# A change to a kernel

A Trainium2 kernel in Tile for eight cores. Each change is traced through the code before it is run; then its result is given, and at the end why.

## The inputs

From the reference program:

~~~python
D_MODEL = 1024
BATCH = 1
SEQ = 2048
DEPTH = 1
CHUNK = 64
POOL_WIDTH = D_MODEL // 2
POOL_GROUPS = 4
POOL_GROUP_DIM = POOL_WIDTH // POOL_GROUPS
POOL_WINDOWS = (2, 4, 8, 16)
CONV_WIDTH = D_MODEL // 2
CONV_K = 31
D_FF = 4 * D_MODEL
IN_COLS = POOL_WIDTH + 2 * CONV_WIDTH + 2 * D_MODEL
EPS = 1e-6
kernel_name = "hybrid_pool_conformer_conv_gated_block"
_drawn_inputs = setup_float32
def setup_float32(seed: int = 0) -> dict:
    key = jax.random.key(0)
    ks = jax.random.split(key, 20)
    L, D = DEPTH, D_MODEL
    nrm = lambda k, shape, fan_in: jax.random.normal(k, shape, jnp.float32) * (fan_in ** -0.5)
    gain = lambda k, shape: 1.0 + 0.05 * jax.random.normal(k, shape, jnp.float32)
    return {
        "x": jax.random.normal(ks[0], (BATCH, SEQ, D), jnp.float32),
        "norm_mix_pre": gain(ks[1], (L, D)),
        "w_in": nrm(ks[2], (L, D, IN_COLS), D),
        "pool_w": nrm(ks[3], (L, POOL_GROUPS, POOL_GROUP_DIM, POOL_GROUP_DIM), POOL_GROUP_DIM),
        "pool_scale": gain(ks[4], (L, POOL_WIDTH)),
        "w_pool_out": nrm(ks[5], (L, POOL_WIDTH, D), POOL_WIDTH),
        "conv_w": nrm(ks[6], (L, CONV_K, CONV_WIDTH), CONV_K),
        "conv_b": 0.02 * jax.random.normal(ks[7], (L, CONV_WIDTH), jnp.float32),
        "conv_ln_g": gain(ks[8], (L, CONV_WIDTH)),
        "conv_ln_b": 0.02 * jax.random.normal(ks[9], (L, CONV_WIDTH), jnp.float32),
        "w_conv_out": nrm(ks[10], (L, CONV_WIDTH, D), CONV_WIDTH),
        "w_o": nrm(ks[11], (L, D, D), D),
        "norm_mix_post": gain(ks[12], (L, D)),
        "norm_mlp_pre": gain(ks[13], (L, D)),
        "w_up": nrm(ks[14], (L, D, D_FF), D),
        "w_down": nrm(ks[15], (L, D_FF, D), D_FF),
        "norm_mlp_post": gain(ks[16], (L, D)),
    }
def setup_float32(seed=0):
    import zlib
    import numpy as np
    out = dict(_drawn_inputs(seed))
    spreads = {}
    factors = {'conv_b': 3.583, 'conv_ln_b': 6.818}
    for name, (base, spread) in spreads.items():
        noise = np.random.default_rng([zlib.crc32(name.encode()), seed]).standard_normal(out[name].shape)
        drawn = base * np.exp(spread * noise) if base else spread * noise
        out[name] = __import__('jax').numpy.asarray(drawn.astype(out[name].dtype))
    for name, factor in factors.items():
        out[name] = (out[name] * factor).astype(out[name].dtype)
    return out
def setup_inputs():
    return {k: jnp.asarray(v).astype(jnp.bfloat16) for k, v in setup_float32(0).items()}
~~~

## The kernel

This version passes the check below.

~~~python
import contextlib
import numpy as np
import concourse.bass as bass
from concourse import mybir
from concourse.libnrt import PhysicalAddress, get_dma_mask_from_physical, logical_to_physical_core_id
BF = mybir.dt.bfloat16
F32 = mybir.dt.float32
ACT = mybir.ActivationFunctionType
ALU = mybir.AluOpType
D = 1024
S = 2048
R = 256
H = 32
HU = 16
RH = R + H
RU = R + HU
EPS = 1e-6
KB = 1024
VW = 280
def input_shard_spec():
    return {"x": (None, ("core_a", "core_b", "hbm"), None)}
def _consts():
    t = np.zeros((8, 128, 64), np.float32)
    for c in range(8):
        for g, w in enumerate((2, 4, 8, 16)):
            for i in range(16):
                t[c, :, g * 16 + i] = 1.0 / min(c * R + i + 1, w)
    return t
def _sums():
    p = np.arange(128)
    return (p[:, None] % 32 == p[None, :] % 32).astype(np.float32)
def kernel(tc, ins, outs):
    nc = tc.nc
    out = outs[0]
    x = ins["x"]
    pid_a = nc.scalar.partition_id()
    cst_d = nc.inline_tensor(_consts(), name="cst_tab")
    sum_d = nc.inline_tensor(_sums(), name="sum_tab")
    with contextlib.ExitStack() as ctx:
        cp = ctx.enter_context(tc.sbuf_pool(name="cp", bufs=1))
        sp = ctx.enter_context(tc.sbuf_pool(name="sp", bufs=2))
        E0 = 136 * KB
        SL = [8 * KB * i for i in range(13)]
        G0 = 104 * KB
        offs = {}
        def at(name, shape, dt_, off):
            offs[name] = off
            return cp.tile(shape, dt_, name=name, tag=name, offset=off)
        eoff = [E0]
        def seq(name, shape, dt_):
            n = mybir.dt.size(dt_)
            for d_ in shape[1:]:
                n *= d_
            t = at(name, shape, dt_, eoff[0])
            eoff[0] += (n + 31) // 32 * 32
            return t
        ps = ctx.enter_context(tc.psum_pool(name="ps", bufs=4))
        pn = ctx.enter_context(tc.psum_pool(name="pn", bufs=4))
        def pst(name, dt_=F32):
            return ps.tile([128, 512], dt_, name=name, tag="mm")
        def nat(name):
            return pn.tile([128, 512], F32, name=name, tag="nat")
        xa = seq("xa", [128, 2, D], BF)
        cst = seq("cst", [128, 64], F32)
        idf = seq("idf", [128, 128], F32)
        idb = seq("idb", [128, 128], BF)
        g1r = seq("g1r", [8, 128], BF)
        for i in range(2):
            for h in (0, 512):
                nc.sync.dma_start(out=xa[:, i, h:h + 512], in_=x[0, 128 * i:128 * i + 128, h:h + 512])
        vrow = seq("vrow", [64, 128], BF)
        nc.gpsimd.dma_start(out=g1r[:], in_=ins["norm_mix_pre"][0, :].rearrange("(r p) -> r p", p=128))
        nc.scalar.preload_act_table(ACT.Sigmoid)
        nc.gpsimd.memset(idb[:], 1.0)
        nc.gpsimd.affine_select(idb[:], idb[:], [[1, 128]], ALU.is_equal, 0.0, base=0, channel_multiplier=-1)
        nc.gpsimd.dma_start(out=vrow[16:32, :], in_=ins["conv_w"][0, 27:31, :].rearrange("k (r p) -> (k r) p", p=128))
        cwr = seq("cwr", [112, 4, 32], BF)
        w_in = ins["w_in"][0, :, :].rearrange("(k p) n -> p k n", p=128)
        def after(inst, prev):
            tc.add_manual_dep(inst.ins, prev.ins.name, mybir.DependencyInfo(mybir.DependencyClass.NoSync, mybir.DependencyReason.DATA), reason="order")
            return inst
        chain = []
        def big(t_ap, src, depth=2):
            d = nc.sync.dma_start(out=t_ap, in_=src)
            if len(chain) >= depth:
                tc.add_manual_dep(d.ins, chain[-depth], mybir.DependencyInfo(mybir.DependencyClass.Sync, mybir.DependencyReason.DATA), reason="load depth")
            chain.append(d.ins.name)
        def wload(src, k, n, nm, off, depth=2):
            t = at(nm, [128, k, n], BF, off)
            big(t[:], src, depth)
            return t
        wglu = []
        for c, cuts in ((1, (0, 1, 2, 4, 6, 8)), (0, (0, 2, 4, 6, 8))):
            t = at(f"wglu{c}", [128, 8, 512], BF, SL[c])
            for k0, k1 in zip(cuts, cuts[1:]):
                big(t[:, k0:k1, :], w_in[:, k0:k1, 512 + c * 512:1024 + c * 512], 6)
            wglu.append(t)
        wgate, wa = wglu
        cw = ins["conv_w"]
        for j in range(4):
            nc.sync.dma_start(out=cwr[:, j, :], in_=cw[0, j:28:4, :].rearrange("q (G c) -> q G c", c=32))
        wpool = at("wpool", [128, 8, 512], BF, SL[2])
        for h in range(2):
            big(wpool[:, :, 256 * h:256 * h + 256], w_in[:, :, 256 * h:256 * h + 256], 5)
        for nm, r0, n in (("pool_scale", 0, 4), ("conv_b", 4, 4), ("conv_ln_g", 8, 4), ("conv_ln_b", 12, 4)):
            nc.sync.dma_start(out=vrow[r0:r0 + n, :], in_=ins[nm][0, :].rearrange("(r p) -> r p", p=128))
        nc.sync.dma_start(out=vrow[32:64, :], in_=ins["norm_mlp_pre"][0:1, :].rearrange("o (r p) -> o r p", p=128).to_broadcast([4, 8, 128]))
        wg = [wload(w_in[:, :, 1536 + 512 * i: 1536 + 512 * (i + 1)], 8, 512, f"wg{i}", SL[3 + i], 3 - i) for i in range(2)]
        wg += [wload(w_in[:, :, 1536 + 512 * i: 1536 + 512 * (i + 1)], 8, 512, f"wg{i}", SL[3 + i]) for i in range(2, 4)]
        pw = seq("pw", [128, 4, 128], BF)
        nc.sync.dma_start(out=pw[:], in_=ins["pool_w"][0, :, :, :].rearrange("g c d -> c g d"))
        wpo = wload(ins["w_pool_out"][0, :, :].rearrange("(k p) n -> p k n", p=128), 4, 1024, "wpo", SL[7])
        wco = wload(ins["w_conv_out"][0, :, :].rearrange("(k p) n -> p k n", p=128), 4, 1024, "wco", SL[8])
        w_o = ins["w_o"][0, :, :].rearrange("(k p) n -> p k n", p=128)
        wo = [wload(w_o[:, 4 * i:4 * i + 4, :], 4, 1024, f"wo{i}", SL[9 + i]) for i in range(2)]
        w_up = ins["w_up"][0, :, :].rearrange("(k p) n -> p k n", p=128)
        def load_up(i):
            return wload(w_up[:, :, 512 * i:512 * (i + 1)], 8, 512, f"wup{i}", SL[(11, 0, 1, 2, 3, 4, 12, 5)[i]])
        wup = [load_up(0)]
        ones = seq("ones", [128, 128], BF)
        nc.vector.memset(ones[:], 1.0)
        F32R = mybir.dt.float32r
        mhalf = seq("mhalf", [128, 2], F32)
        nc.vector.memset(mhalf[:], -0.5)
        epst = seq("epst", [128, 1], F32)
        nc.vector.memset(epst[:], EPS)
        warm = at("warm", [128, 512], BF, SL[12])
        nc.vector.memset(warm[:], 0.0)
        ones32 = at("ones32", [128, 128], F32, SL[12] + KB)
        nc.vector.memset(ones32[:], 1.0)
        nc.vector.tensor_copy(idf[:], idb[:])
        eye = seq("eye", [128, 32], F32)
        nc.vector.tensor_tensor(eye[:], idf[:, 0:32], idf[:, 32:64], ALU.add)
        for b in (2, 3):
            leye = nc.vector.tensor_tensor(eye[:], eye[:], idf[:, 32 * b:32 * b + 32], ALU.add)
        hv = seq("hv", [128, 4, H], BF)
        hu = seq("hu", [128, 4, HU], F32)
        nc.vector.memset(hv[:], 0.0)
        nc.vector.memset(hu[:], 0.0)
        ROWS = ((0, 64), (64, 64), (128, 64), (192, 32), (224, 32))
        NG = len(ROWS)
        WID = [D * n // 128 for _, n in ROWS]
        goff = [128 * r0 for r0, _ in ROWS]
        everys = [at(f"every{i}", [128, 8, WID[i]], BF, G0 + goff[i]) for i in range(NG)]
        cc = ctx.enter_context(tc.collective(replica_groups=[list(range(8))], shared_outs=[t[:] for t in (hv, hu, *everys)], sems=2 + NG - 2 + 4))
        def arms(engines):
            for arm in tc.SwitchCoreId(engines, n=256):
                rank = arm.logical % 8
                base = arm.logical - rank
                phys = [logical_to_physical_core_id(base + r, arm.node_id_4) for r in range(8)]
                yield arm, rank, phys
        def send(arm, phys, rank, to, dst, src, sem):
            pa = PhysicalAddress.from_phys(phys[to], node_id=arm.node_id_4)
            cc.remote_dma(dst, src, remote_sem=sem, pid=pa.pnc, routing_id=pa.rid, dma_engine_mask=get_dma_mask_from_physical(phys[rank], phys[to]))
        def count(phys, frm, to):
            return get_dma_mask_from_physical(phys[frm], phys[to]).bit_count()
        pw0 = pst("pwarm")
        for i in range(4):
            nc.tensor.matmul(pw0[:], lhsT=ones[:], rhs=warm[:], start=True, stop=True)
        def pow_half(dst, src, w):
            return nc.gpsimd.tensor_tensor(dst, src, mhalf[:src.shape[0], :w], ALU.pow)
        def small(nm):
            return sp.tile([128, 1], F32, name=nm, tag=nm)
        def mean_sq(sa, sb, nm, prev=None):
            ms = small(nm)
            f_ = nc.vector.tensor_scalar(sa[:], sa[:], 1.0 / D, EPS, ALU.mult, ALU.add)
            if prev:
                after(f_, prev)
            nc.vector.tensor_scalar(ms[:], sb[:], 1.0 / D, sa[:], ALU.mult, ALU.add)
            rs = sp.tile([128, 1], F32, name=nm + "r", tag=nm + "r")
            pow_half(rs[:], ms[:], 1)
            return rs
        F32R = mybir.dt.float32r
        hT = seq("hT", [128, 8, R], BF)
        offM = eoff[0]
        eoff[0] += 4608
        offV = eoff[0]
        eoff[0] += 16 * KB + 1280
        jk = [at(f"jk{i}", [128, D], BF, offV + 2 * KB * i) for i in range(4)]
        g1T = seq("g1T", [128, 8], F32)
        sx = [[small(f"sx{i}{h}") for h in range(2)] for i in range(2)]
        def sumsq(i, dv=None, ac=None):
            d = nc.vector.tensor_tensor_reduce(jk[2 * i][:, :512], xa[:, i, :512], xa[:, i, :512], 1.0, 0.0, ALU.mult, ALU.add, sx[i][0][:])
            a = nc.scalar.activation(jk[2 * i + 1][:, :512], xa[:, i, 512:], ACT.Square, accum_out=sx[i][1][:])
            after(d, dv)
            if ac:
                after(a, ac)
        def rdiag(i):
            rs = mean_sq(sx[i][0], sx[i][1], f"n1{i}", dv)
            nc.vector.tensor_scalar(dfx[:, 128 * i:128 * i + 128], idf[:], rs[:], None, ALU.mult)
        sumsq(0, leye)
        pTs = [pn.tile([128, 2, R], BF, name="pT", tag="nat") for _ in range(4)]
        for i in range(2):
            for k in (0, 2, 1, 3, 4, 6, 5, 7):
                xt = nc.tensor.transpose(pTs[2 * (k // 4) + k % 2][:, k // 2 % 2, 128 * i:128 * i + 128], xa[:, i, k * 128:(k + 1) * 128], idb[:])
                if i == 1 and k == 2:
                    ptg = pst("ptg", BF)
                    after(nc.tensor.transpose(ptg[:, :8], g1r[:], idb[:8, :8]), xt)
                    nc.vector.tensor_copy(g1T[:], ptg[:, :8])
        for k in range(0, 8, 2):
            dv = nc.vector.tensor_scalar(hT[:, k, :], pTs[2 * (k // 4)][:, k // 2 % 2, :], g1T[:, k:k + 1], None, ALU.mult)
            ac = nc.scalar.activation(hT[:, k + 1, :], pTs[2 * (k // 4) + 1][:, k // 2 % 2, :], ACT.Copy, scale=g1T[:, k + 1:k + 2])
        sumsq(1, dv, ac)
        dfx = sp.tile([128, R], F32, name="dfx", tag="dfx", bufs=1)
        rdiag(0)
        rdiag(1)
        def mm(p, w, rhs, nk):
            for k in range(nk):
                nc.tensor.matmul(p, lhsT=w(k), rhs=rhs(k), start=(k == 0), stop=(k == nk - 1))
        v = seq("v", [128, 4, RH], BF)
        vs = seq("vs", [128, 4, R], BF)
        bc1 = seq("bc1", [128, R], F32)
        def scaled(p):
            t = sp.tile([128, R], F32, name="rl", tag="f1k", bufs=5)
            nc.vector.tensor_tensor(t[:], p[:, :R], bc1[:], ALU.mult)
            return t
        pgs = [pst("pg") for _ in range(4)]
        for k in range(8):
            for ct in range(4):
                lg = nc.tensor.matmul(pgs[ct][:, :R], lhsT=wgate[:, k, ct * 128:ct * 128 + 128], rhs=hT[:, k, :], start=(k == 0), stop=(k == 7))
        pas = {}
        def glu_a(cs, ks):
            for k in ks:
                for c_ in cs:
                    if k == 0:
                        pas[c_] = nat("pa")
                    m_ = nc.tensor.matmul(pas[c_][:, :R], lhsT=wa[:, k, c_ * 128:c_ * 128 + 128], rhs=hT[:, k, :], start=(k == 0), stop=(k == 7))
            return m_
        lg = glu_a(range(4), range(0, 1))
        pbx = pgs[3][:, R:]
        after(nc.tensor.matmul(pbx, lhsT=ones32[:].bitcast(F32R), rhs=dfx[:].bitcast(F32R), start=True, stop=True), lg)
        nc.scalar.copy(bc1[:], pbx[:, :R])
        hTn = at("hTn", [128, 8, R], BF, SL[1])
        for k in range(8):
            nc.gpsimd.tensor_tensor(hTn[:, k, :], hT[:, k, :], bc1[:], ALU.mult)
        sgs = []
        for ct in range(4):
            sg = sp.tile([128, R], BF, name="sg", tag="bh", bufs=4)
            lsg = nc.scalar.activation(sg[:], scaled(pgs[ct])[:], ACT.Sigmoid)
            sgs.append(sg)
        glu_a(range(4), range(1, 4))
        glu_a((0, 1), range(4, 8))
        for ct in range(4):
            if ct == 2:
                glu_a((2, 3), range(4, 8))
            pa = pas[ct]
            nc.vector.tensor_tensor(v[:, ct, H:], scaled(pa)[:], sgs[ct][:], ALU.mult)
            if ct == 2:
                pt = pst("pt", BF)
                nc.tensor.transpose(pt[:, 128:240], cwr[:].rearrange("p j c -> p (j c)"), idb[:112, :112])
                wq = seq("wq", [128, 112], BF)
                nc.vector.tensor_copy(wq[:], pt[:, 128:240])
                wst = at("wst", [128, 112, 32], BF, SL[12])
                for h in range(4):
                    hs = slice(28 * h, 28 * h + 28)
                    nc.gpsimd.tensor_tensor(wst[:, hs, :], eye[:, None, :].to_broadcast([128, 28, 32]),
                                            wq[:, hs, None].to_broadcast([128, 28, 32]), ALU.mult)
        V = at("V", [128, 4, 4, VW], BF, offV)
        offs["ups"] = offV
        sga = at("sga", [128, 8, R], BF, offV + 9088)
        sgb = at("sgb", [128, 8, R], BF, offV + 9088 + 4 * KB)
        after(nc.scalar.dma_start(out=cst[:], in_=cst_d[bass.ds(pid_a, 1), :, :].rearrange("o p f -> (o p) f")), lsg)
        vsd = seq("vsd", [128, 4, H], BF)
        nc.vector.tensor_copy(vsd[:], v[:, :, R:])
        for arm, rank, phys in arms([mybir.EngineType.Pool]):
            if rank < 7:
                send(arm, phys, rank, rank + 1, hv[:], vsd[:], cc.sems[0])
            else:
                cc.wait_entry_barrier(synchronizes=[hv[:]])
            if rank > 0:
                cc.wait_inc(cc.sems[0], count(phys, rank - 1, rank), acquire=[hv[:]])
        us, lus = [], []
        usd = seq("usd", [128, 4, HU], F32)
        for g in range(4):
            pu = pst("pu")
            mm(pu[:, :R], lambda k: wpool[:, k, g * 128:(g + 1) * 128], lambda k: hT[:, k, :], 8)
            u = at(f"u{g}", [128, RU], F32, offM + 1152 * g)
            lu = nc.vector.tensor_tensor(u[:, HU:], pu[:, :R], bc1[:], ALU.mult)
            nc.scalar.copy(usd[:, g, :], u[:, RU - HU:])
            us.append(u)
            lus.append(lu)
        vT = seq("vT", [128, 64], F32)
        vTb = seq("vTb", [128, 64], BF)
        def vtrans(b, prev):
            b = slice(b, b + 32)
            for i in range(0, 128, 32):
                prev = after(nc.vector.transpose(vTb[i:i + 32, b], vrow[b, i:i + 32]), prev)
            return nc.vector.tensor_copy(vT[:, b], vTb[:, b])
        vtrans(0, lus[2])
        cx = at("cx", [128, 4, R], F32, SL[0])
        for ct in range(4):
            nc.vector.tensor_scalar(cx[:, ct, :], v[:, ct, H:], vT[:, 28 + ct:29 + ct], vT[:, 4 + ct:5 + ct], ALU.mult, ALU.add)
            for sh in (1, 2):
                w_ = vT[:, 28 - 4 * sh + ct:29 - 4 * sh + ct]
                lcx = nc.vector.scalar_tensor_tensor(cx[:, ct, sh:], v[:, ct, H:RH - sh], w_, cx[:, ct, sh:], ALU.mult, ALU.add)
        for arm, rank, phys in arms([mybir.EngineType.Pool]):
            if rank < 7:
                send(arm, phys, rank, rank + 1, hu[:], usd[:], cc.sems[1])
            if rank > 0:
                cc.wait_inc(cc.sems[1], count(phys, rank - 1, rank), acquire=[hu[:]])
        def replicas(g, js):
            for j in js:
                replicas.last = nc.vector.tensor_copy(V[32 * j:32 * j + 32, g, :, :], v[32 * g:32 * g + 32, :, 2 + j:2 + j + VW])
        pooled = seq("pooled", [128, 4, R], BF)
        mixed = seq("mixed", [128, 4, R], BF)
        vcb = seq("vcb", [128, 4, R], BF)
        vsq = seq("vsq", [128, 4, R], BF)
        def gates(dst, half, ts, prev=None):
            for t in ts:
                pgt = pst("pgt")
                w = wg[half * 2 + t // 4]
                for k in range(8):
                    nc.tensor.matmul(pgt[:, :R], lhsT=w[:, k, (t % 4) * 128:(t % 4) * 128 + 128], rhs=hTn[:, k, :], start=(k == 0), stop=(k == 7))
                sg_ = nc.scalar.activation(dst[:, t, :], pgt[:, :R], ACT.Sigmoid)
                if prev:
                    after(sg_, prev)
        gates(sga, 0, range(4))
        after(nc.vector.tensor_copy(v[:, :, 0:H], hv[:]), lcx)
        for i in range(8):
            if i < 7:
                gates(*((sga, 0, [4 + i]) if i < 4 else (sgb, 1, [i - 4])))
            replicas(i // 2, (0, 1) if i % 2 == 0 else (2, 3))
        for sh in (1, 2):
            t = sp.tile([128, 4, 2], F32, name="cxt", tag="cxt")
            lcx = nc.vector.tensor_tensor(t[:, :, :sh], v[:, :, H - sh:H], vT[:, 28 - 4 * sh:32 - 4 * sh, None].to_broadcast([128, 4, sh]), ALU.mult)
            after(lcx, replicas.last)
            lcx = nc.vector.tensor_tensor(cx[:, :, 0:sh], cx[:, :, 0:sh], t[:, :, :sh], ALU.add)
        accv, accq = [], []
        lcv = None
        for ct in range(4):
            pc = pst("pc")
            for q in range(7):
                for g in range(4):
                    c_ = nc.tensor.matmul(pc[32 * g:32 * g + 32, :R], lhsT=wst[:, q * 16 + ct * 4 + g, :], rhs=V[:, g, ct, 4 * q:4 * q + R],
                                     start=(q == 0), stop=(q == 6), tile_position=(0, 32 * g))
                    if lcv:
                        after(c_, lcv)
                    lcv = c_
            nc.vector.tensor_tensor(vcb[:, ct, :], pc[:, :R], cx[:, ct, :], ALU.add)
            nc.scalar.activation(vsq[:, ct, :], vcb[:, ct, :], ACT.Square)
            if ct:
                for src, acc, eng in ((vcb, accv, nc.vector), (vsq, accq, nc.gpsimd)):
                    if ct == 1:
                        acc.append(sp.tile([128, R], F32, name="acc", tag="f1k", bufs=5))
                    if ct == 3:
                        acc.append(sp.tile([128, R], BF, name="acb", tag="acb", bufs=2))
                    a_ = eng.tensor_tensor(acc[-1][:], src[:, 0, :] if ct == 1 else acc[0][:], src[:, ct, :], ALU.add)
                    if src is vcb:
                        lacc = a_
        for g in (3, 2, 1, 0):
            eng = nc.gpsimd if g < 3 else nc.vector
            u = us[g]
            ch = eng.tensor_copy(u[:, 0:HU], hu[:, g, :])
            if g == 3:
                after(ch, replicas.last)
            cur, lo = u, 0
            for j in range(g + 1):
                sh = 1 << j
                nxt = sp.tile([128, RH], F32, name=f"ws{j}", tag="wsd" if g == 3 else "wsp")
                lo += sh
                eng.tensor_tensor(nxt[:, lo:RU], cur[:, lo:RU], cur[:, lo - sh:RU - sh], ALU.add)
                cur = nxt
            wn = 2 << g
            tmp = sp.tile([128, 16], F32, name="ptmp")
            eng.tensor_tensor(tmp[:], cur[:, HU:HU + 16], cst[:, g * 16:16 + g * 16], ALU.mult)
            eng.tensor_tensor(pooled[:, g, 0:16], tmp[:], u[:, HU:HU + 16], ALU.subtract)
            lpl = after(nc.vector.scalar_tensor_tensor(pooled[:, g, 16:], cur[:, HU + 16:RU], 1.0 / wn, u[:, HU + 16:], ALU.mult, ALU.subtract), lcx if g == 2 else lacc)
        vtrans(32, lpl)
        gates(sgb, 1, [3, 4])
        st = pst("st")
        for c0, acc in ((0, accv), (R, accq)):
            nc.tensor.matmul(st[:, c0:c0 + R], lhsT=ones[:], rhs=acc[1][:], start=True, stop=True)
        mu = seq("mu", [128, R], F32)
        lmu = nc.scalar.activation(mu[:], st[:, 0:R], ACT.Copy, scale=1.0 / 512)
        var = seq("var", [128, R], F32)
        nc.vector.tensor_tensor(var[:], mu[:], mu[:], ALU.mult)
        nc.vector.scalar_tensor_tensor(var[:], st[:, R:], 1.0 / 512, var[:], ALU.mult, ALU.subtract)
        lvar = nc.vector.tensor_scalar(var[:], var[:], 0.0, None, ALU.max)
        lts = after(nc.scalar.preload_act_table(ACT.Abs_reciprocal_sqrt), lmu)
        lrs = var
        lars = nc.scalar.activation(lrs[:], var[:], ACT.Abs_reciprocal_sqrt, bias=epst[:])
        lts = after(nc.scalar.preload_act_table(ACT.Sigmoid), lars)
        for g in range(4):
            pm = nat("pm")
            nc.tensor.matmul(pm[:, :R], lhsT=pw[:, g, :], rhs=pooled[:, g, :], start=True, stop=True)
            lmx = after(nc.vector.tensor_scalar(mixed[:, g, :], pm[:, :R], vT[:, g:g + 1], None, ALU.mult), lvar)
        cen = []
        for ct in range(4):
            t1 = sp.tile([128, R], F32, name="cen", tag="f1k", bufs=5)
            c_ = nc.gpsimd.tensor_tensor(t1[:], vcb[:, ct, :], mu[:], ALU.subtract)
            cen.append(t1)
        gates(sgb, 1, range(5, 8), lts)
        yls = at("yl", [128, 4, R], BF, offV)
        for ct in range(4):
            lyl = after(nc.vector.tensor_tensor(yls[:, ct, :], cen[ct][:], lrs[:], ALU.mult), lmx)
        for ct in range(4):
            yl = yls[:, ct, :]
            t4 = sp.tile([128, R], BF, name="ln4", tag="bh", bufs=4)
            lid = nc.scalar.activation(t4[:], yl, ACT.Sigmoid, scale=vT[:, 8 + ct:9 + ct], bias=vT[:, 12 + ct:13 + ct])
            ya = sp.tile([128, R], BF, name="ya", tag="acb", bufs=2)
            lya = nc.gpsimd.tensor_scalar(ya[:], yl, vT[:, 8 + ct:9 + ct], vT[:, 12 + ct:13 + ct], ALU.mult, ALU.add)
            after(nc.vector.tensor_tensor(vs[:, ct, :], ya[:], t4[:], ALU.mult), lyl)
        wup += [load_up(i) for i in range(1, 8)]
        after(nc.scalar.preload_act_table(ACT.Abs_reciprocal_sqrt), lid)
        def rrms(dst, src, bias, scale=1.0 / D):
            nc.scalar.activation(dst, src, ACT.Abs_reciprocal_sqrt, scale=scale, bias=bias)
        mg = at("mg", [128, 8, R], BF, offM)
        for t in range(8):
            pA = pst("pA")
            mm(pA[:, :R], lambda k: wpo[:, k, t * 128:(t + 1) * 128], lambda k: mixed[:, k, :], 4)
            nc.vector.tensor_tensor(mg[:, t, :], pA[:, :R], sga[:, t, :], ALU.mult)
        for t in range(8):
            pB = pst("pB")
            mm(pB[:, :R], lambda k: wco[:, k, t * 128:(t + 1) * 128], lambda k: vs[:, k, :], 4)
            t5 = sp.tile([128, R], BF, name="mb", tag="bh", bufs=4)
            nc.vector.tensor_tensor(t5[:], pB[:, :R], sgb[:, t, :], ALU.mult)
            nc.vector.tensor_tensor(mg[:, t, :], t5[:], mg[:, t, :], ALU.add)
        gpost = seq("gpost", [128, D], BF)
        after(nc.gpsimd.dma_start(out=gpost[:], in_=ins["norm_mix_post"][0:1, :].to_broadcast([128, D])), lya)
        w_dn = ins["w_down"][0, :, :].rearrange("(k p) n -> p k n", p=128)
        def load_dn(i):
            return wload(w_dn[:, 4 * i:4 * i + 4, :], 4, 1024, f"wdn{i}", SL[(6, 7, 8, 9, 10, 11, 0, 1)[i]])
        wdn = [load_dn(i) for i in range(3)]
        x1 = at("x1", [128, 2, D], F32, offs["pooled"])
        x1b = at("x1b", [128, 2, D], BF, offs["v"])
        h2T = at("h2T", [128, 8, R], BF, offs["hT"])
        r24 = seq("r24", [128, 2, 2], F32)
        ups = at("ups", [128, 32, R], BF, offV)
        rs_o = [None, None]
        po_sq = {}
        def oproj(rt, h, ks=range(8)):
            hs = slice(h * 512, h * 512 + 512)
            if ks[0] == 0:
                po_sq[rt, h] = (nat("po"), small("ss" + "ab"[h]))
            po, sq = po_sq[rt, h]
            for k in ks:
                nc.tensor.matmul(po[:], lhsT=mg[:, k, rt * 128:(rt + 1) * 128], rhs=wo[k // 4][:, k % 4, hs], start=(k == 0), stop=(k == 7))
            if ks[-1] == 7:
                jk = sp.tile([128, D], BF, name="junk", tag="junk", bufs=1)
                nc.scalar.activation(jk[:, :512], po[:], ACT.Square, accum_out=sq[:])
                nc.vector.tensor_tensor(x1[:, rt, hs], po[:], gpost[:, hs], ALU.mult)
        def onorm(rt):
            sa, sb = po_sq[rt, 0][1], po_sq[rt, 1][1]
            rs_o[rt] = small(f"rso{rt}")
            nc.vector.tensor_scalar(sa[:], sa[:], 1.0 / D, EPS, ALU.mult, ALU.add)
            rrms(rs_o[rt][:], sb[:], sa[:])
            for h in range(2):
                hs = slice(h * 512, h * 512 + 512)
                nc.vector.scalar_tensor_tensor(x1b[:, rt, hs], x1[:, rt, hs], rs_o[rt][:], xa[:, rt, hs], ALU.mult, ALU.add)
        def trans(rt):
            for h in range(2):
                p = ps.tile([128, 4, 128], BF, name="p2T", tag="mm")
                for k in range(4):
                    nc.tensor.transpose(p[:, k, :], x1b[:, rt, (h * 4 + k) * 128:(h * 4 + k + 1) * 128], idb[:])
                if h == 0:
                    nc.vector.tensor_tensor(h2T[:, 0:4, rt * 128:(rt + 1) * 128], p[:], vT[:, 32:36, None].to_broadcast([128, 4, 128]), ALU.mult)
                else:
                    for k in range(4, 8):
                        nc.scalar.activation(h2T[:, k, rt * 128:(rt + 1) * 128], p[:, k - 4, :], ACT.Copy, scale=vT[:, 32 + k:33 + k])
        h2t = at("h2t", [128, 8, 128], BF, offs["mu"])
        def dtrans(js, prev):
            for j in js:
                for i in range(4):
                    prev = after(nc.vector.transpose(h2t[32 * i:32 * i + 32, :, 32 * j:32 * j + 32],
                                                     x1b[32 * j:32 * j + 32, 1, :].rearrange("r (t i c) -> i r t c", i=4, c=32)[i]), prev)
            return prev
        def dscale():
            for k in range(4):
                nc.scalar.activation(h2T[:, k, 128:], h2t[:, k, :], ACT.Copy, scale=vT[:, 32 + k:33 + k])
            return nc.vector.tensor_tensor(h2T[:, 4:8, 128:], h2t[:, 4:8, :], vT[:, 36:40, None].to_broadcast([128, 4, 128]), ALU.mult)
        def norm2(rt):
            jk = sp.tile([128, D], BF, name="junk", tag="junk", bufs=1)
            s2 = small("s2")
            nc.scalar.activation(jk[:], x1b[:, rt, :], ACT.Square, accum_out=s2[:])
            nc.vector.tensor_scalar(s2[:], s2[:], 1.0 / D, EPS, ALU.mult, ALU.add)
            nc.vector.reciprocal(r24[:, rt, 0:1], s2[:])
            nc.vector.scalar_tensor_tensor(r24[:, rt, 1:2], r24[:, rt, 0:1], 1.0 / D, r24[:, rt, 0:1], ALU.mult, ALU.mult)
        def up_mm(p, f, rs_):
            w = wup[f // 4]
            mm(p, lambda k: w[:, k, (f % 4) * 128:(f % 4) * 128 + 128], lambda k: h2T[:, k, rs_], 8)
        def up_quad(rt, f0):
            p = nat("pq")
            for i in range(4):
                up_mm(p[:, i * 128:(i + 1) * 128], f0 + i, slice(rt * 128, rt * 128 + 128))
            return p
        def up_quad_evac(rt, f0, p):
            t = at(f"rl{rt}_{f0}", [128, 4, 128], F32, offs["mg"] + 2 * KB * (f0 // 4 % 2))
            r_ = nc.vector.tensor_scalar(t[:], p[:].rearrange("p (f r) -> p f r", f=4), 0.0, None, ALU.max)
            nc.scalar.activation(ups[:, f0:f0 + 4, rt * 128:(rt + 1) * 128], t[:], ACT.Square)
            return r_
        oproj(0, 0)
        oproj(0, 1)
        onorm(0)
        oproj(1, 0)
        oproj(1, 1, range(0, 5))
        trans(0)
        oproj(1, 1, range(5, 8))
        onorm(1)
        norm2(0)
        ld = up_quad_evac(0, 0, up_quad(0, 0))
        for n in range(1, 6):
            p = up_quad(0, 4 * n)
            if n < 5:
                ld = dtrans([n - 1], ld)
            if n == 4:
                ld = after(dscale(), ld)
            ld = after(up_quad_evac(0, 4 * n, p), ld)
        norm2(1)
        for n in range(6):
            lup = up_quad_evac(1, 4 * n, up_quad(1, 4 * n))
            if n in (2, 4):
                rt = n // 2 - 1
                after(nc.vector.scalar_tensor_tensor(x1[:, rt, :], x1[:, rt, :], rs_o[rt][:], xa[:, rt, :], ALU.mult, ALU.add), lup)
        wdn += [load_dn(i) for i in (3, 4, 5, 6, 7)]
        for f in range(24, 32):
            pf = pst("pf")
            up_mm(pf[:, :R], f, slice(0, R))
            rl = sp.tile([128, R], F32, name="rl", tag="f1k", bufs=5)
            lup = nc.vector.tensor_scalar(rl[:], pf[:, :R], 0.0, None, ALU.max)
            nc.scalar.activation(ups[:, f, :], rl[:], ACT.Square)
        assert eoff[0] <= 208 * KB - 15 * KB, eoff[0] / KB
        sums = seq("sums", [128, 128], F32)
        after(nc.gpsimd.dma_start(out=sums[:], in_=sum_d[:, :]), lya)
        gmlp = seq("gmlp", [128, D], BF)
        after(nc.gpsimd.dma_start(out=gmlp[:], in_=ins["norm_mlp_post"][0:1, :].to_broadcast([128, D])), lya)
        gms = {}
        for n in (64, 32):
            w_ = D * n // 128
            gms[n] = at(f"gm{n}", [128, w_], BF, offs["xa"] + (0 if n == 64 else KB))
            for q in range(128 // n):
                after(nc.vector.tensor_copy(gms[n][n * q:n * q + n, :], gmlp[n * q:n * q + n, w_ * q:w_ * q + w_]), lup)
        res, fgs, xg, rg = [], [], [], []
        for i, (r0, n) in enumerate(ROWS):
            w_ = WID[i]
            res.append(everys[i][:, 0, :])
            fgs.append(at(f"fg{i}", [128, w_], F32, SL[2] + goff[i] // 4))
            xg.append(at(f"xg{i}", [128, w_], F32, SL[3] + goff[i] // 4))
            rg.append(seq(f"rg{i}", [128, 2], F32))
            for q in range(128 // n):
                nc.vector.tensor_copy(rg[i][n * q:n * q + n, :], r24[r0 % 128:r0 % 128 + n, r0 // 128, :])
                nc.vector.tensor_copy(xg[i][n * q:n * q + n, :], x1[r0 % 128:r0 % 128 + n, r0 // 128, w_ * q:w_ * q + w_])
        nc.vector.tensor_scalar(sums[:], sums[:], rg[NG - 1][:, 1:2], None, ALU.mult)
        sqs = {}
        def dn(i, ks):
            r0, n = ROWS[i]
            w_ = WID[i]
            if ks[0] == 0:
                sqs[i] = (nat("pd"), small("ssq"))
            pd = sqs[i][0]
            for k in ks:
                for q in range(128 // n):
                    nc.tensor.matmul(pd[n * q:n * q + n, :w_], lhsT=ups[:, k, r0:r0 + n], rhs=wdn[k // 4][:, k % 4, w_ * q:w_ * q + w_],
                                     start=(k == 0), stop=(k == 31), tile_position=(0, n * q))
        def dn_sq(i):
            pd, sq = sqs[i]
            w_ = WID[i]
            jk = sp.tile([128, D], BF, name="junk", tag="junk", bufs=1)
            nc.scalar.activation(jk[:, :w_], pd[:, :w_], ACT.Square, accum_out=sq[:])
        def dn_sum(i):
            rs = small("rsd")
            sq = sqs[i][1]
            n = ROWS[i][1]
            if i == NG - 1:
                pt_ = pst("psum")
                nc.tensor.matmul(pt_[:, 0:1], lhsT=sums[:].bitcast(F32R), rhs=sq[:].bitcast(F32R), start=True, stop=True)
                rrms(rs[:], pt_[:, 0:1], epst[:], 1.0)
                return rs
            if n == 32:
                t = small("sqp")
                for p0, p1 in ((0, 64), (64, 0)):
                    nc.vector.tensor_tensor(t[p0:p0 + 64, :], sq[p0:p0 + 64, :], sq[p1:p1 + 64, :], ALU.add)
                sq = t
            o = small("sqo")
            for p0 in range(0, 128, n):
                p1 = p0 ^ n
                nc.vector.tensor_tensor(o[p0:p0 + n, :], sq[p0:p0 + n, :], sq[p1:p1 + n, :], ALU.add)
            rrms(rs[:], o[:], epst[:], rg[i][:, 1:2])
            return rs
        def dn_fg(i):
            pd = sqs[i][0]
            w_ = WID[i]
            nc.vector.scalar_tensor_tensor(fgs[i][:], pd[:, :w_], rg[i][:, 0:1], gms[ROWS[i][1]][:], ALU.mult, ALU.mult)
        def store(i, eng, qs):
            r0, n = ROWS[i]
            Q = 128 // n
            o = out[0, :, :].rearrange("(r x) (q c) -> q x r c", r=8, q=Q)[:, r0:r0 + n, :, :]
            if qs is None:
                eng.dma_start(out=o[:, :, 0, :], in_=everys[i][:, 0, :])
                return
            for q in qs:
                eng.dma_start(out=o[q][:, 1:, :], in_=everys[i][n * q:n * q + n, 1:, :])
        def gather(*gs):
            tail = gs[-1] == NG - 1
            cuts = (0, 1, 2, 3, 4) if tail else (0, 4)
            parts = [(q0, q1, next(gsems)) for q0, q1 in zip(cuts, cuts[1:])]
            for arm, rank, phys in arms([mybir.EngineType.Pool, mybir.EngineType.SP]):
                if rank:
                    if tail:
                        for j in range(NG - 1):
                            nc.gpsimd.memset(everys[j][0:1, 0, 0:1], 0.0)
                    for q0, q1, sem in parts:
                        for i in gs:
                            ps_ = slice(32 * q0, 32 * q1)
                            send(arm, phys, rank, 0, everys[i][ps_, rank, :], res[i][ps_, :], sem)
                else:
                    for i in gs:
                        store(i, nc.gpsimd if tail else nc.sync, None)
                    for q0, q1, sem in parts:
                        cc.wait_inc(sem, len(gs) * sum(count(phys, r, 0) for r in range(1, 8)), acquire=[everys[i][32 * q0:32 * q1, 1:, :] for i in gs])
                        for i in gs:
                            Q = 128 // ROWS[i][1]
                            for q in range(Q * q0 // 4, Q * q1 // 4):
                                store(i, nc.gpsimd if tail and q == 1 else nc.sync, (q,))
        gsems = iter(cc.sems[2:])
        dn(0, range(32))
        dn_sq(0)
        dn_fg(0)
        for i in range(NG):
            if i + 1 < NG:
                dn(i + 1, range(8))
            rs = dn_sum(i)
            if i == NG - 1:
                dn_fg(i)
            nc.vector.scalar_tensor_tensor(res[i], fgs[i][:], rs[:], xg[i][:], ALU.mult, ALU.add)
            if i:
                gather(*((0, 1) if i == 1 else (i,)))
            if i + 1 < NG:
                dn(i + 1, range(8, 32))
                dn_sq(i + 1)
                if i + 2 < NG:
                    dn_fg(i + 1)
~~~

## The check

Each version is built for the chip and then run in the instruction-level simulator with its race detector on. The run must end, and the outputs must be finite and agree with the reference within bounds. A version can fail by a data race, a semaphore race, a deadlock, NaN or inf, wrong values, a read of memory that it has not written, or a refusal by the build. The simulator fills memory that was never written with NaN and refuses most reads of bytes that still belong to an earlier tile. Tile gives a tile its slot at its first write; tiles of one tag take their slots in the order in which the code first writes them, while other ready work may be reordered; a deadlock over slots is found when the kernel is built.

## Change 1, to the kernel above

~~~diff
--- before.py
+++ after.py
@@ -74,6 +74,7 @@
         nc.gpsimd.memset(idb[:], 1.0)
         nc.gpsimd.affine_select(idb[:], idb[:], [[1, 128]], ALU.is_equal, 0.0, base=0, channel_multiplier=-1)
         nc.gpsimd.dma_start(out=vrow[16:32, :], in_=ins["conv_w"][0, 27:31, :].rearrange("k (r p) -> (k r) p", p=128))
+        nc.gpsimd.dma_start(out=vrow[40:64, :], in_=ins["norm_mix_post"][0:1, :].rearrange("o (r p) -> o r p", p=128).to_broadcast([3, 8, 128]))
         cwr = seq("cwr", [112, 4, 32], BF)
         w_in = ins["w_in"][0, :, :].rearrange("(k p) n -> p k n", p=128)
         def after(inst, prev):
@@ -104,7 +105,7 @@
             big(wpool[:, :, 256 * h:256 * h + 256], w_in[:, :, 256 * h:256 * h + 256], 5)
         for nm, r0, n in (("pool_scale", 0, 4), ("conv_b", 4, 4), ("conv_ln_g", 8, 4), ("conv_ln_b", 12, 4)):
             nc.sync.dma_start(out=vrow[r0:r0 + n, :], in_=ins[nm][0, :].rearrange("(r p) -> r p", p=128))
-        nc.sync.dma_start(out=vrow[32:64, :], in_=ins["norm_mlp_pre"][0:1, :].rearrange("o (r p) -> o r p", p=128).to_broadcast([4, 8, 128]))
+        nc.sync.dma_start(out=vrow[32:40, :], in_=ins["norm_mlp_pre"][0, :].rearrange("(r p) -> r p", p=128))
         wg = [wload(w_in[:, :, 1536 + 512 * i: 1536 + 512 * (i + 1)], 8, 512, f"wg{i}", SL[3 + i], 3 - i) for i in range(2)]
         wg += [wload(w_in[:, :, 1536 + 512 * i: 1536 + 512 * (i + 1)], 8, 512, f"wg{i}", SL[3 + i]) for i in range(2, 4)]
         pw = seq("pw", [128, 4, 128], BF)
@@ -201,9 +202,15 @@
             dv = nc.vector.tensor_scalar(hT[:, k, :], pTs[2 * (k // 4)][:, k // 2 % 2, :], g1T[:, k:k + 1], None, ALU.mult)
             ac = nc.scalar.activation(hT[:, k + 1, :], pTs[2 * (k // 4) + 1][:, k // 2 % 2, :], ACT.Copy, scale=g1T[:, k + 1:k + 2])
         sumsq(1, dv, ac)
+        xT0t = sp.tile([128, D], BF, name="xT0", tag="junk", bufs=1)
+        xT0 = xT0t[:].rearrange("p (a c b r) -> p a c b r", a=2, c=2, b=2)
+        for q in (0, 1):
+            nc.scalar.copy(xT0[:, 0, q, :, :], pTs[q][:, :, 0:128])
         dfx = sp.tile([128, R], F32, name="dfx", tag="dfx", bufs=1)
         rdiag(0)
         rdiag(1)
+        for q in (0, 1):
+            nc.vector.tensor_copy(xT0[:, 1, q, :, :], pTs[2 + q][:, :, 0:128])
         def mm(p, w, rhs, nk):
             for k in range(nk):
                 nc.tensor.matmul(p, lhsT=w(k), rhs=rhs(k), start=(k == 0), stop=(k == nk - 1))
@@ -403,7 +410,7 @@
         wup += [load_up(i) for i in range(1, 8)]
         after(nc.scalar.preload_act_table(ACT.Abs_reciprocal_sqrt), lid)
         def rrms(dst, src, bias, scale=1.0 / D):
-            nc.scalar.activation(dst, src, ACT.Abs_reciprocal_sqrt, scale=scale, bias=bias)
+            return nc.scalar.activation(dst, src, ACT.Abs_reciprocal_sqrt, scale=scale, bias=bias)
         mg = at("mg", [128, 8, R], BF, offM)
         for t in range(8):
             pA = pst("pA")
@@ -420,25 +427,83 @@
         w_dn = ins["w_down"][0, :, :].rearrange("(k p) n -> p k n", p=128)
         def load_dn(i):
             return wload(w_dn[:, 4 * i:4 * i + 4, :], 4, 1024, f"wdn{i}", SL[(6, 7, 8, 9, 10, 11, 0, 1)[i]])
-        wdn = [load_dn(i) for i in range(3)]
-        x1 = at("x1", [128, 2, D], F32, offs["pooled"])
+        x1 = [at(f"x1{i}", [128, D], F32, offs["pooled"] + 4 * KB * i) for i in range(2)]
         x1b = at("x1b", [128, 2, D], BF, offs["v"])
         h2T = at("h2T", [128, 8, R], BF, offs["hT"])
         r24 = seq("r24", [128, 2, 2], F32)
         ups = at("ups", [128, 32, R], BF, offV)
         rs_o = [None, None]
+        gg = seq("gg", [128, 8], F32)
+        nc.vector.tensor_tensor(gg[:], vT[:, 32:40], vT[:, 40:48], ALU.mult)
+        xg0 = at("xg0T", [128, 8, 128], F32, SL[6])
+        tb = at("tb", [128, 8, 128], F32, SL[6] + 4 * KB)
+        sb = at("sb", [128, 8, 128], BF, offs["pooled"])
+        rsT = at("rsT", [128, 128], F32, offs["pooled"] + 2 * KB)
+        for a in range(2):
+            for b in range(2):
+                for c in range(2):
+                    k = 4 * a + 2 * b + c
+                    after(nc.gpsimd.tensor_scalar(xg0[:, k, :], xT0[:, a, c, b, :], vT[:, 32 + k:33 + k], None, ALU.mult), lya)
+        po0 = [nat("po") for _ in range(4)]
+        def oproj_t():
+            def om(t, ks):
+                for k in ks:
+                    nc.tensor.matmul(po0[t % 4][:, t // 4 * 128:t // 4 * 128 + 128], lhsT=wo[k // 4][:, k % 4, t * 128:t * 128 + 128], rhs=mg[:, k, 0:128],
+                                     start=(k == 0), stop=(k == 7))
+            for t in range(4):
+                om(t, range(7))
+            for t in range(4):
+                om(t, (7,))
+            acc = None
+            for b in range(4):
+                om(4 + b, range(8))
+                sq = sp.tile([128, R], F32, name="osq", tag="f1k", bufs=5)
+                nc.scalar.activation(sq[:], po0[b][:, :R], ACT.Square)
+                for t in (b, 4 + b):
+                    nc.vector.tensor_scalar(tb[:, t, :], po0[b][:, t // 4 * 128:t // 4 * 128 + 128], gg[:, t:t + 1], None, ALU.mult)
+                if b:
+                    nx = sp.tile([128, R], BF, name="oacb", tag="acb", bufs=2) if b == 3 else sp.tile([128, R], F32, name="oac", tag="f1k", bufs=5)
+                    nc.vector.tensor_tensor(nx[:], acc[:], sq[:], ALU.add)
+                    acc = nx
+                else:
+                    acc = sq
+            return acc
+        def onorm_t(acc, prev):
+            for h in range(2):
+                prev = after(nc.tensor.matmul(po0[0][:, 256:384], lhsT=ones[:], rhs=acc[:, 128 * h:128 * h + 128], start=(h == 0), stop=(h == 1)), prev)
+            for h in range(2):
+                prev = after(nc.tensor.matmul(po0[1][:, 256:257], lhsT=acc[:, 128 * h:128 * h + 128], rhs=ones[:, 0:1], start=(h == 0), stop=(h == 1)), prev)
+            rrms(rsT[:], po0[0][:, 256:384], epst[:])
+            rs_o[0] = small("rso0")
+            lr = rrms(rs_o[0][:], po0[1][:, 256:257], epst[:])
+            for eng, k0, k1 in ((nc.gpsimd, 5, 8), (nc.vector, 0, 2), (nc.vector, 2, 5)):
+                eng.tensor_tensor(tb[:, k0:k1, :], tb[:, k0:k1, :], rsT[:, None, :].to_broadcast([128, k1 - k0, 128]), ALU.mult)
+                eng.tensor_tensor(h2T[:, k0:k1, 0:128], tb[:, k0:k1, :], xg0[:, k0:k1, :], ALU.add)
+            for t in range(8):
+                after(nc.scalar.activation(sb[:, t, :], po0[t % 4][:, t // 4 * 128:t // 4 * 128 + 128], ACT.Copy, scale=vT[:, 40 + t:41 + t]), lr)
+            return prev
+        def dback(js, prev):
+            for j in js:
+                for i in range(4):
+                    prev = after(nc.vector.transpose(x1b[32 * j:32 * j + 32, 0, :].rearrange("r (t i c) -> i r t c", i=4, c=32)[i],
+                                                     sb[32 * i:32 * i + 32, :, 32 * j:32 * j + 32]), prev)
+            return prev
         po_sq = {}
-        def oproj(rt, h, ks=range(8)):
+        def oproj(rt, h, ks=range(8), prev=None):
             hs = slice(h * 512, h * 512 + 512)
             if ks[0] == 0:
-                po_sq[rt, h] = (nat("po"), small("ss" + "ab"[h]))
+                po_sq[rt, h] = (pst("po"), small("ss" + "ab"[h]))
             po, sq = po_sq[rt, h]
             for k in ks:
-                nc.tensor.matmul(po[:], lhsT=mg[:, k, rt * 128:(rt + 1) * 128], rhs=wo[k // 4][:, k % 4, hs], start=(k == 0), stop=(k == 7))
+                m_ = nc.tensor.matmul(po[:], lhsT=mg[:, k, rt * 128:(rt + 1) * 128], rhs=wo[k // 4][:, k % 4, hs], start=(k == 0), stop=(k == 7))
+                if prev:
+                    after(m_, prev)
+                prev = m_
             if ks[-1] == 7:
                 jk = sp.tile([128, D], BF, name="junk", tag="junk", bufs=1)
                 nc.scalar.activation(jk[:, :512], po[:], ACT.Square, accum_out=sq[:])
-                nc.vector.tensor_tensor(x1[:, rt, hs], po[:], gpost[:, hs], ALU.mult)
+                nc.vector.tensor_tensor(x1[rt][:, hs], po[:], gpost[:, hs], ALU.mult)
+            return prev
         def onorm(rt):
             sa, sb = po_sq[rt, 0][1], po_sq[rt, 1][1]
             rs_o[rt] = small(f"rso{rt}")
@@ -446,17 +511,7 @@
             rrms(rs_o[rt][:], sb[:], sa[:])
             for h in range(2):
                 hs = slice(h * 512, h * 512 + 512)
-                nc.vector.scalar_tensor_tensor(x1b[:, rt, hs], x1[:, rt, hs], rs_o[rt][:], xa[:, rt, hs], ALU.mult, ALU.add)
-        def trans(rt):
-            for h in range(2):
-                p = ps.tile([128, 4, 128], BF, name="p2T", tag="mm")
-                for k in range(4):
-                    nc.tensor.transpose(p[:, k, :], x1b[:, rt, (h * 4 + k) * 128:(h * 4 + k + 1) * 128], idb[:])
-                if h == 0:
-                    nc.vector.tensor_tensor(h2T[:, 0:4, rt * 128:(rt + 1) * 128], p[:], vT[:, 32:36, None].to_broadcast([128, 4, 128]), ALU.mult)
-                else:
-                    for k in range(4, 8):
-                        nc.scalar.activation(h2T[:, k, rt * 128:(rt + 1) * 128], p[:, k - 4, :], ACT.Copy, scale=vT[:, 32 + k:33 + k])
+                nc.vector.scalar_tensor_tensor(x1b[:, rt, hs], x1[rt][:, hs], rs_o[rt][:], xa[:, rt, hs], ALU.mult, ALU.add)
         h2t = at("h2t", [128, 8, 128], BF, offs["mu"])
         def dtrans(js, prev):
             for j in js:
@@ -471,7 +526,7 @@
         def norm2(rt):
             jk = sp.tile([128, D], BF, name="junk", tag="junk", bufs=1)
             s2 = small("s2")
-            nc.scalar.activation(jk[:], x1b[:, rt, :], ACT.Square, accum_out=s2[:])
+            nc.scalar.activation(jk[:], (x1b[:, rt, :] if rt else x1[0][:]), ACT.Square, accum_out=s2[:])
             nc.vector.tensor_scalar(s2[:], s2[:], 1.0 / D, EPS, ALU.mult, ALU.add)
             nc.vector.reciprocal(r24[:, rt, 0:1], s2[:])
             nc.vector.scalar_tensor_tensor(r24[:, rt, 1:2], r24[:, rt, 0:1], 1.0 / D, r24[:, rt, 0:1], ALU.mult, ALU.mult)
@@ -488,15 +543,13 @@
             r_ = nc.vector.tensor_scalar(t[:], p[:].rearrange("p (f r) -> p f r", f=4), 0.0, None, ALU.max)
             nc.scalar.activation(ups[:, f0:f0 + 4, rt * 128:(rt + 1) * 128], t[:], ACT.Square)
             return r_
-        oproj(0, 0)
-        oproj(0, 1)
-        onorm(0)
-        oproj(1, 0)
-        oproj(1, 1, range(0, 5))
-        trans(0)
-        oproj(1, 1, range(5, 8))
+        oacc = oproj_t()
+        lm = oproj(1, 0, range(6))
+        lm = onorm_t(oacc, lm)
+        lm = oproj(1, 0, range(6, 8), lm)
+        lm = oproj(1, 1, range(8), lm)
         onorm(1)
-        norm2(0)
+        wdn = [load_dn(i) for i in range(3)]
         ld = up_quad_evac(0, 0, up_quad(0, 0))
         for n in range(1, 6):
             p = up_quad(0, 4 * n)
@@ -508,9 +561,13 @@
         norm2(1)
         for n in range(6):
             lup = up_quad_evac(1, 4 * n, up_quad(1, 4 * n))
-            if n in (2, 4):
-                rt = n // 2 - 1
-                after(nc.vector.scalar_tensor_tensor(x1[:, rt, :], x1[:, rt, :], rs_o[rt][:], xa[:, rt, :], ALU.mult, ALU.add), lup)
+            if n < 4:
+                lup = dback([n], lup)
+            if n == 4:
+                after(nc.vector.scalar_tensor_tensor(x1[0][:], x1b[:, 0, :], rs_o[0][:], xa[:, 0, :], ALU.mult, ALU.add), lup)
+                norm2(0)
+            if n == 5:
+                after(nc.vector.scalar_tensor_tensor(x1[1][:], x1[1][:], rs_o[1][:], xa[:, 1, :], ALU.mult, ALU.add), lup)
         wdn += [load_dn(i) for i in (3, 4, 5, 6, 7)]
         for f in range(24, 32):
             pf = pst("pf")
@@ -538,7 +595,7 @@
             rg.append(seq(f"rg{i}", [128, 2], F32))
             for q in range(128 // n):
                 nc.vector.tensor_copy(rg[i][n * q:n * q + n, :], r24[r0 % 128:r0 % 128 + n, r0 // 128, :])
-                nc.vector.tensor_copy(xg[i][n * q:n * q + n, :], x1[r0 % 128:r0 % 128 + n, r0 // 128, w_ * q:w_ * q + w_])
+                nc.vector.tensor_copy(xg[i][n * q:n * q + n, :], x1[r0 // 128][r0 % 128:r0 % 128 + n, w_ * q:w_ * q + w_])
         nc.vector.tensor_scalar(sums[:], sums[:], rg[NG - 1][:, 1:2], None, ALU.mult)
         sqs = {}
         def dn(i, ks):
~~~

### Trace

1. Hunks in order.
 - A gpsimd DMA puts three copies of `norm_mix_post` in `vrow[40:64]`; the `norm_mlp_pre` load shrinks to `vrow[32:40]`.
 - `xT0` (tag `junk`, `bufs=1`) copies columns 0:128 of each `pTs` tile out of PSUM.
 - `rrms` returns its instruction.
 - The `load_dn` 0..2 calls move later; `x1` becomes two 4 KiB tiles at `offs["pooled"]` and +4 KiB; `gg`, `xg0T`, `tb`, `sb`, `rsT` and four `nat` tiles `po0` are added; `oproj_t`, `onorm_t` and `dback` appear.
 - `oproj` uses `pst` and a PE order chain; `trans` is removed.
 - `norm2(0)` reads `x1[0]`; the driver sequence, the quad loop and the `xg` copies follow.

2. `vrow`. Does every row still get written, and once? Rows 0:16 come from four sync DMAs, 16:32 from `conv_w`, 32:40 and 40:64 from the two edited DMAs: 3*8 = 24 rows, no overlap. The source `[1,8,128]` broadcast to `[3,8,128]` has 24*128 elements, as the destination has. `vtrans(32, lpl)` transposes `vrow[32:64, ...]`, so `vT[:, 32+k]` is the mlp gain and `vT[:, 40+k]` the post gain for block k. Columns 48:64 are unused copies. `gg` multiplies columns 32:40 by 40:48, program-order after `vtrans`, so its bytes are written.

3. `xT0` indexing. Transposes go to `pTs[2 * (k // 4) + k % 2][:, k // 2 % 2, ...]`. With k = 4a+2b+c that is tile 2a+c, middle index b. The copies fill `xT0[:, 0, q]` from `pTs[q]` and `xT0[:, 1, q]` from `pTs[2 + q]`, dims (b, r). The reader takes `xT0[:, a, c, b, :]`. Trips k=0 (tile 0, b 0), k=3 (tile 1, b 1) and k=7 (tile 3, b 1) agree. These are raw x values; the g1 factor goes only into `hT`. ScalarE and VectorE may read bf16 from PSUM.

4. Do the new reads of `pTs` block the `nat` slots for ever? `glu_a` needs all four, so `pa` waits for these copies. The VectorE pair follows `rdiag(1)`, which needs `sx` and a gpsimd pow, neither of which needs `glu_a`. `pbx`, after `glu_a`, consumes `dfx`. The arrows run one way.

5. Tag `junk` with one slot: `xT0` holds it until eight gpsimd `tensor_scalar` ops have read it. The next writer is the Square in `oproj(1, 0, range(6, 8), lm)`. Those gpsimd ops need `vT`, `lya` and the bytes at SL[6], hence the end of the `wg3` reads in `gates(sgb, 1, range(5, 8), lts)`. None of that needs an `oproj` result, so the slot is freed.

6. SL[6] sharing. `xg0T` is 8*128*4 = 4096 bytes and `tb` another 4096 at +4 KiB, exactly SL[6]. `wdn0` is 4*1024*2 = 8192 at the same place. Is its first write before theirs? The call now stands after `onorm_t`, so the DMA waits for the `h2T` adds. On the sync queue the seven `load_up` loads are already ahead; `wdn0` holds none that `h2T` needs.

7. The `pooled` region. `sb` is 2048 bytes over `pooled`, `rsT` 512 bytes at +2 KiB over `mixed`; `x1[0]` covers both, `x1[1]` covers `vcb` and `vsq`. `x1[0]` is created before `sb`; does that give it the bytes early? A slot is taken at first write, and `x1[0]` is first written at n == 4, after `dback` for n = 0..3 has read all of `sb`, and after `rsT` was used. `pooled` and `mixed` were last read by the `pm` and `pA` matmuls, before `mg` is complete.

8. PSUM groups in `po0`. For t = 0..3 banks 0..3 take k = 0..6, then k = 7: one open group per bank. `om(4 + b, range(8))` then starts at columns 128:256 of bank b. The Trainium skill's PSUM page says `first_mm` clears written bits for the whole bank, not data; the group at columns 0:128 is already closed, so nothing is lost. In `onorm_t` bank 0 columns 256:384 run h = 0, 1, then bank 1 column 256, with `prev` ordering them. The interleaved `oproj(1, 0)` group lives in its own `mm` bank. ACT and DVE reads of these banks beside PE writes are within one tile, where Tile serialises by bank.

9. Arithmetic of row tile 0. `wo` as lhsT with `mg[:, k, 0:128]` gives [feature, row]. `sq` covers blocks b and 4+b; the sum over b = 0..3 leaves two halves, and the ones matmuls add the partitions and both halves: 1024 features per row. With scale 1/D and bias `epst` this is the required norm, once broadcast into `rsT` and once as [row,1] in `rs_o[0]`. `ones` and `oacb` are both BF. `h2T` = po*gg*rs + x*g, the old product distributed. Blocks 5:8, 0:2, 2:5 cover 0..7.

10. `dback`: does it restore [row, feature]? The output view for (j, i) is rows 32j.., features t*128+32i+c; the input is `sb[32i.., t, 32j..]`. Transposing each 32x32 block matches, and j = 0..3, i = 0..3 fill everything. It writes `x1b[:, 0, :]`, disjoint from the half that `dtrans` and `norm2(1)` read. Then `x1[0]` = `x1b`*`rs_o[0]` + `xa`, since `sb` holds po*post gain without rs. `norm2(0)` squares that and writes `r24[:, 0]` before the `rg` copies. The branch passes through one bf16 rounding, relative about 2^-9, a small loss.

11. Slot turnover. `po0` takes four `nat` slots after `pm`. `up_quad(0, 0)` waits for the `sb` copies after `lr`; these need only `onorm_t` results, already ahead of it on PE. Tag `f1k` has five slots for four `osq` and two `oac`: `osq0` and `osq1` die at the first add, so the chain never needs more than three. `acb` takes `oacb` as its next tile after `ya` is consumed.

12. Space and rules. The sequence grows by 32 bytes for `gg`. The running total reaches 136 KiB + 53,120 bytes at the assert, against 57 KiB = 58,368. No gpsimd operand is in PSUM; no DVE op has two PSUM inputs or SBUF inputs in different quadrants. The name `sb` inside `onorm` is local, so `dback` keeps the tile. `trans` has no caller left, and no explicit semaphore wait changed.

13. Weighing: no step ended in a fault. The riskiest new access is `x1[0]` over `sb` and `rsT`, closed by its first write at `if n == 4:` after the last `dback`. The remaining doubt is slot order across `junk`, `nat` and SL[6], and the bf16 branch. The forecast is a pass.

Verdict before the run: it passes the check (chance of passing: 82 in 100).

### Result

The version passed the check.

## Why change 1 passed

A near version deadlocked:

~~~text
concourse.bass_interp.DeadlockException: Deadlock detected!
Tile po_2060 (needed by I-2062, InstMatmult from kernel.py::498) is waiting for a slot of tag 'nat' of pool 'pn' (bufs=4); all of that tag's slots are held by po_1969, po_1970, po_1971, po_1972.
Tile xg0T_1957 (needed by I-1961, InstTensorScalarPtr from kernel.py::447) is waiting for a slot of tag 'xg0T' (without tag= or offset=, a tile's tag is its name) of pool 'cp' (bufs=1); live tiles on the bytes of that tag's free slots: wdn0_1944.
[cut]
~~~

From that version to this one (the hunks that bear on the fault; 6 others are left out):

~~~diff
--- before.py
+++ after.py
@@ -428,6 +428,5 @@
         def load_dn(i):
             return wload(w_dn[:, 4 * i:4 * i + 4, :], 4, 1024, f"wdn{i}", SL[(6, 7, 8, 9, 10, 11, 0, 1)[i]])
-        wdn = [load_dn(i) for i in range(3)]
-        x1 = at("x1", [128, 2, D], F32, offs["pooled"])
+        x1 = [at(f"x1{i}", [128, D], F32, offs["pooled"] + 4 * KB * i) for i in range(2)]
         x1b = at("x1b", [128, 2, D], BF, offs["v"])
         h2T = at("h2T", [128, 8, R], BF, offs["hT"])
@@ -490,15 +490,19 @@
             return prev
         po_sq = {}
-        def oproj(rt, h, ks=range(8)):
+        def oproj(rt, h, ks=range(8), prev=None):
             hs = slice(h * 512, h * 512 + 512)
             if ks[0] == 0:
-                po_sq[rt, h] = (nat("po"), small("ss" + "ab"[h]))
+                po_sq[rt, h] = (pst("po"), small("ss" + "ab"[h]))
             po, sq = po_sq[rt, h]
             for k in ks:
-                nc.tensor.matmul(po[:], lhsT=mg[:, k, rt * 128:(rt + 1) * 128], rhs=wo[k // 4][:, k % 4, hs], start=(k == 0), stop=(k == 7))
+                m_ = nc.tensor.matmul(po[:], lhsT=mg[:, k, rt * 128:(rt + 1) * 128], rhs=wo[k // 4][:, k % 4, hs], start=(k == 0), stop=(k == 7))
+                if prev:
+                    after(m_, prev)
+                prev = m_
             if ks[-1] == 7:
                 jk = sp.tile([128, D], BF, name="junk", tag="junk", bufs=1)
                 nc.scalar.activation(jk[:, :512], po[:], ACT.Square, accum_out=sq[:])
-                nc.vector.tensor_tensor(x1[:, rt, hs], po[:], gpost[:, hs], ALU.mult)
+                nc.vector.tensor_tensor(x1[rt][:, hs], po[:], gpost[:, hs], ALU.mult)
+            return prev
         def onorm(rt):
             sa, sb = po_sq[rt, 0][1], po_sq[rt, 1][1]
@@ -541,9 +545,10 @@
             return r_
         oacc = oproj_t()
-        oproj(1, 0, range(6))
-        onorm_t(oacc)
-        oproj(1, 0, range(6, 8))
-        oproj(1, 1)
+        lm = oproj(1, 0, range(6))
+        lm = onorm_t(oacc, lm)
+        lm = oproj(1, 0, range(6, 8), lm)
+        lm = oproj(1, 1, range(8), lm)
         onorm(1)
+        wdn = [load_dn(i) for i in range(3)]
         ld = up_quad_evac(0, 0, up_quad(0, 0))
         for n in range(1, 6):
@@ -560,8 +565,8 @@
                 lup = dback([n], lup)
             if n == 4:
-                after(nc.vector.scalar_tensor_tensor(x1[:, 0, :], x1b[:, 0, :], rs_o[0][:], xa[:, 0, :], ALU.mult, ALU.add), lup)
+                after(nc.vector.scalar_tensor_tensor(x1[0][:], x1b[:, 0, :], rs_o[0][:], xa[:, 0, :], ALU.mult, ALU.add), lup)
                 norm2(0)
             if n == 5:
-                after(nc.vector.scalar_tensor_tensor(x1[:, 1, :], x1[:, 1, :], rs_o[1][:], xa[:, 1, :], ALU.mult, ALU.add), lup)
+                after(nc.vector.scalar_tensor_tensor(x1[1][:], x1[1][:], rs_o[1][:], xa[:, 1, :], ALU.mult, ALU.add), lup)
         wdn += [load_dn(i) for i in (3, 4, 5, 6, 7)]
         for f in range(24, 32):
~~~

The easiest place to break is slot order on shared bytes. `xg0T` and `tb` fill SL[6], which `wdn0` also uses. In the near version `wdn = [load_dn(i) for i in range(3)]` stood before the `xg0` writes, and the message shows the result: `xg0T_1957` waits on `wdn0_1944`. That cycle closes in the code: `wdn0` is freed only after the `dn` matmuls, these need `ups`, `ups` needs rows 0:128 of `h2T`, and those need `xg0`. Now the loads follow `onorm(1)`, so `wdn0` comes after both tiles. The rule, that a slot is given at the first write, is the check's.

The second message line is `po_2060`, likely the first `oproj(1, 0)` tile, waiting for `nat`, whose four slots hold `po0`. They are freed by the `sb` copies, written after that matmul. `pst("po")` takes the tile out of `nat`. Whether this wait alone would deadlock was not run.

Splitting `x1` removes another cycle, which the cut message does not name: one `x1` tile covers `sb`, its first write precedes `dback`, and `dback` is ordered behind the row-tile-1 quads that need `x1`. Now `x1[0]` is first written at `if n == 4:`.

On a chip. No chip run of this version is shown, and a pass in the simulator leaves that open.

The trace in hindsight. The forecast was right. Step 6 decided it, by placing the `wdn0` write after the `h2T` adds; step 7 closed `x1[0]` over `sb`, and steps 8 and 11 covered the `mm` tile and `nat` turnover without saying that `nat` would have clashed for `oproj`.

Step 12 is false where it says "no DVE op has two PSUM inputs or SBUF inputs in different quadrants": in unchanged `dn_sum`, `sq[p0:p0 + 64, :]` and `sq[p1:p1 + 64, :]` start at partitions 0 and 64. The added operations do not do this. Its total of 53,120 bytes recounts correctly.

The result settles the doubts of step 13 on `junk`, `nat`, SL[6] and the bf16 branch, for the simulator.

To carry over. When a change puts new tiles on bytes or tags that later loads or matmul groups also use, check which tile is written first, and whether freeing it depends on the one that waits.
